# A change to a kernel

A Trainium2 kernel in raw Bass. Each change is traced through the code before it is run; then its result is given, and at the end why.

## The inputs

From the reference program:

~~~python
D_MODEL = 1024
BATCH = 1
SEQ = 512
DEPTH = 1
GRID_W = 64
POOL_WINDOWS = (2, 4, 8, 16)
POOL_WIDTH = D_MODEL // 2
POOL_GROUP = POOL_WIDTH // len(POOL_WINDOWS)
ATTN_HEADS = 8
HEAD_DIM = (D_MODEL // 2) // ATTN_HEADS
ATTN_WIDTH = ATTN_HEADS * HEAD_DIM
MIX_WIDTH = POOL_WIDTH + ATTN_WIDTH
WIN_ROWS_MAX = 8
WIN_COLS = 16
N_EXPERTS = 16
EC_CAPACITY = 2
D_EXPERT = 2 * D_MODEL
PLE_DIM = 256
RMS_EPS = 1e-6
DEPTH_2 = 2
N_A_LAYERS = DEPTH_2 // 2
N_B_LAYERS = DEPTH_2 - N_A_LAYERS
EPS = 1e-6
CHUNK = 128
A_WIDTH = 2 * D_MODEL
A_GROUP_WIDTH = 256
A_GROUPS = A_WIDTH // A_GROUP_WIDTH
HEAD_DIM_2 = 128
DILATED_GROUPS = ((128, 1), (512, 4), (2048, 16))
N_GROUPS = len(DILATED_GROUPS)
Q_HEADS_PER_GROUP = D_MODEL // HEAD_DIM_2
KV_HEADS_PER_GROUP = 2
Q_PER_KV = Q_HEADS_PER_GROUP // KV_HEADS_PER_GROUP
N_Q_HEADS = N_GROUPS * Q_HEADS_PER_GROUP
N_KV_HEADS = N_GROUPS * KV_HEADS_PER_GROUP
B_WIDTH = Q_HEADS_PER_GROUP * HEAD_DIM_2
BAND = 128
def setup_inputs(seed=0):
    out = dict(first_inputs(seed))
    for name, value in second_inputs(seed + 1).items():
        if name != "x":
            out[name + "_2"] = value
    return out
def setup_inputs(seed=0):
    import zlib
    import numpy as np
    out = dict(_drawn_inputs(seed))
    spreads = {}
    factors = {'norm_mix': 4.053,
     'pool_scale': 4.054,
     'q_norm': 8.0,
     'k_norm': 8.0,
     'rpb': 5.334,
     'norm_ffn': 4.328,
     'norm_ple': 8.0,
     'norm_ple_post': 6.953,
     'a_ada_b_2': 8.0,
     'a_norm_g_2': 6.822,
     'a_sgu_g_2': 8.0,
     'a_b_spatial_2': 8.0,
     'kv_ada_b_2': 8.0,
     'kv_norm_g_2': 8.0,
     'k_norm_g_2': 8.0,
     'b_ada_b_2': 8.0,
     'b_norm_g_2': 8.0,
     'b_q_norm_g_2': 8.0}
    for name, (base, spread) in spreads.items():
        noise = np.random.default_rng([zlib.crc32(name.encode()), seed]).standard_normal(out[name].shape)
        drawn = base * np.exp(spread * noise) if base else spread * noise
        out[name] = __import__('jax').numpy.asarray(drawn.astype(out[name].dtype))
    for name, factor in factors.items():
        out[name] = (out[name] * factor).astype(out[name].dtype)
    return out
~~~

## The kernel

This version passes the check below. Parts that the changes do not touch are left out, as marked.

~~~python
from contextlib import ExitStack
import numpy as np
import concourse.bass as bass
from concourse import mybir
P = 128
D = 1024
KD = D // P
S = 512
NT = S // P
HD1, H1 = 64, 8
ROWS, COLS = 8, 64
WIN = 16
NE, CAP, F = 16, 64, 2048
# ... lines 14 to 17 left out
SLAB = 2048
SLAB_E = 2 * SLAB
SLABS_E = 12
RING_E = 9
TURN = 3
ADDS = 8 * NE
# ... lines 24 to 69 left out
def bass_kernel(nc, a, out):
# ... lines 71 to 77 left out
    with ExitStack() as ctx:
# ... lines 79 to 82 left out
        RAW = [at(f"raw{i}", 16 + 8 * i, [P, SLAB]) for i in range(RING)]
        WHI = [at(f"w_hi{i}", 48 + 16 * i, [P, SLAB], F32R) for i in range(2)]
        WLO = [at(f"w_lo{i}", 56 + 16 * i, [P, SLAB], F32R) for i in range(2)]
# ... lines 86 to 89 left out
        E_PLACES = (172, 206.84375, 32, 16, 48, 112, 64, 140, 96)
        WE = [at(f"w_expert{i}", kb, [P, SLAB_E]) for i, kb in enumerate(E_PLACES)]
# ... lines 92 to 123 left out
        PROJ_HI = at("w_proj_hi", 96, [P, SLAB], F32R)
        PROJ_LO = at("w_proj_lo", 104, [P, SLAB], F32R)
        PTOK = at("p_tok", 104, [P, NT, 256])
        WORK = [at(f"topk_work{i}", 132 + 2 * i, [NE, S]) for i in range(2)]
        MASK = at("topk_mask", 136, [NE, S])
        TIES = at("rank_ties", 128, [P, S])
        ABOVE = at("rank_above", 132, [P, SLAB])
        WR = at("w_router_sb", 194.5, [P, KD, P // 4])
        FOLD = at("router_fold", 195.5, [P, NE])
        AFF = at("affinity", 192.5, [P, NT, NE + 1])
        POS = at("position", 193, [P, NT, NE + 1])
# ... lines 135 to 194 left out
        stream, n_of, before = [], {"W": [], "A": []}, {}
# ... lines 196 to 306 left out
        for h in range(2):
            for t in range(NT):
                note(("wout", h, t), "dve")
                for u in ((), (0,), (1,), (2, 3))[t] if h else ():
                    note(("turn", u, 0), "act")
                    note(("turn", u, 1), "dve")
# ... lines 313 to 363 left out
            note(("k2", j), "dve")
            if j in (2, 4):
                note(("k2ss", j // 2 - 1), "act")
        for c in range(KV2):
            note(("vf", c), "act")
            if c == 0:
                note(("k2ss", 2), "act")
        for t in range(NT):
            note(("v12", t), "act")
        for t in range(NT):
            note(("v0", t), "act")
        note_norm(5)
        for g in (1, 2):
            for j in range(H2):
                single = g == 2 and j >= 4
                note(("q2", g, j), "head", (6, 7, 1, 6)[j - 4] if single else
                     ((6, 7), (0, 1), (3, 4))[(4 * (g - 1) + j // 2) % 3][j % 2])
                if (g, j) == (2, 0):
                    note(("q2ss", 1, 3), "act", 5)
                if single and j > 4:
                    note(("q2ss", g, str(j - 1)), "act", 2 + 3 * ((j - 1) % 2))
                elif j in (2, 4, 6):
                    note(("q2ss", g, j // 2 - 1), "act", (2, 5, 2)[j // 2 - 1])
        note(("q2ss", 2, "7"), "act", 5)
        note(("q2", 0, 0), "head", 0)
        PAIRS = [(d, t, h) for d in (1, 0) for t in range(NT) for h in range(0, H2, 2)]
        NU = len(PAIRS)
        Q_STEPS = (H2 - 1) * KD
        def first_step(u):
            return u // 2 * 7 + u % 2 * 4 if u <= 16 else Q_STEPS + 2 * (u - 16) if u <= NU else Q_STEPS + 2 * 16 + 4
        def chunk_of(step):
            return ("q2", 0, 1 + step // KD) if step < Q_STEPS else ("z", (step - Q_STEPS) // KD)
        def starts_in(u):
            return [chunk_of(s) for s in range(first_step(u), first_step(u + 1)) if s % KD == 0]
        def ends_in(u):
            return [chunk_of(s) for s in range(first_step(u), first_step(u + 1)) if s % KD == KD - 1]
        def note_chunk(key):
            note(key, "head" if key[0] == "q2" else "act", key[-1] % 2)
        for u in range(NU + 1):
            if u < NU:
                note(("s", u), "dve", 3 + u % 2)
            if u == 0:
                note(("q2ss", 0, 0), "act", 2)
            for key in ends_in(u - 1) if u else []:
                if key[0] == "q2":
                    note(("q2ss",) + key[1:], "act", 2)
            if u == 18:
                note(("nm_t",), "dve", 2)
            if u == 19:
                note(("l_t",), "dve", 2)
            if u == 20:
                note(("dilated",), "dve", 2)
            if u:
                note(("t", u - 1), "act", 5)
            for key in ends_in(u):
                note_chunk(key)
            if u:
                note(("o", u - 1), "o", 6 + (u - 1) % 2)
        note_chunk(("z", 4))
        note(("w_t",), "dve", 2)
        note(("w_d",), "dve", 5)
        note_chunk(("z", 5))
        Z_STEPS = (3, 3, 3, 3, 2, 2, 0, 0)
        for h in range(H2):
            note(("comb", h), "dve", 3 + h % 2)
            count["lo"] += 1
            if h == 2:
                note_chunk(("z", 6))
            if h == 5:
                note_chunk(("z", 7))
        ring[0] = 5
        for h in range(2):
            for t in range(NT):
                note(("bo", h, t), "dve")
        def bank(key):
            return PS[fills[key][3]]
        def fill_no(key):
            return fills[key][0] + 1
        PS = [ctx.enter_context(nc.psum_tensor(f"bank{i}", [P, 512], F32)) for i in range(8)]
        def sem(name):
# ... lines 444 to 449 stand in the diff
        f_hi, f_lo = sem("split_hi"), sem("split_lo")
        freed = {"act": sem("bank_read_by_act"), "dve": sem("bank_read_by_dve"), "lo": f_lo,
                 "head": sem("head_scaled"), "o": sem("outputs_copied")}
        ada_fold = sem("ada_folded")
        s_const, s_rows, s_x = sem("consts_loaded"), sem("rows_loaded"), [sem(f"x_loaded{t}") for t in range(NT)]
        s_wins, s_ga, s_wp, s_cnt = sem("windows_loaded"), sem("gate_a_bias"), sem("w_pool_loaded"), sem("counts_loaded")
        s_rpb, s_pad, s_bias = sem("rpb_loaded"), sem("rpb_zeroed"), sem("bias_loaded")
        s_init, s_cols, s_csil, s_cexp = sem("dve_init"), sem("cols_ready"), sem("c_silu"), sem("c_exp")
        n_sq, n_ms, n_sqrt, n_rstd, n_xn, n_xa = (sem(x) for x in ("norm_sq", "norm_ms", "norm_sqrt", "norm_rstd", "norm_x", "norm_x_act"))
        h_sq, h_rec = sem("head_sq"), sem("head_rec")
        p_step = sem("pool_step")
        a_nm, a_exp, a_rr, a_nrm = sem("neg_max"), sem("exp_done"), sem("row_rec"), sem("probabilities")
        s_grow, s_late, s_wr, s_p, s_wz = sem("gain_row"), sem("late_loaded"), sem("router_loaded"), sem("p_loaded"), sem("router_padded")
        r_used, k_step, k_exp = sem("router_step"), sem("topk_step"), sem("router_exp")
        s_xr, s_shift = sem("rows_rooted"), sem("logits_shifted")
        x_upd = sem("x_updated")
        s_store = sem("stored")
        m_x, m_xt, m_s, m_h, m_c = (sem(x) for x in ("e_gathered", "e_chosen_turned", "e_sel_turned", "e_hidden_turned", "e_combined"))
        v_silu, v_xg, v_xe, v_st, v_ht, v_y = (sem(x) for x in ("e_silu", "e_rows", "e_chosen", "e_sel_t", "e_hidden_t", "e_y"))
        d_selg, d_sel, d_cur, d_hid, d_add = (sem(x) for x in ("e_selg", "e_sel", "e_cur", "e_hidden", "e_added"))
        g_small, s_ws, s_bs, s_gb = sem("gmlp_step"), sem("w_spatial_loaded"), [sem("b_spatial0"), sem("b_spatial1")], sem("gate_b_bias")
        c_step, c_exp = sem("merge_step"), sem("merge_exp")
        c_mid, d_own, d_dil = sem("merge_sum"), sem("own_rows_weighed"), sem("dilated_rows_weighed")
        kv_full, b_full = sem("kv_norm_scaled"), sem("b_norm_scaled")
        used_by, halves = {}, [0]
        def tm_used(ws, key):
            halves[0] += 1
            used_by[ws[0]] = (half_used, halves[0])
            used_by[ws[1]] = (filled, fill_no(key))
        for i, w in W_IN.items():
            used_by[w] = (filled, fill_no(("in", 2 * i + 1)))
        tm_used(W_V[0], ("v", 3))
        for h in range(2):
            tm_used(W_OUT[h], ("wout", h, 3))
        used_by[W_PROJ] = (filled, fill_no(("proj", 1, 3)))
        for h in range(2):
            tm_used(W_PGATE[h], ("pgate", h, 3))
        for h in range(4):
            tm_used(W_AV[h], ("av", h, 3))
        for g in range(8):
            used_by[W_AU[g]] = (filled, fill_no(("au", g, 1)))
            used_by[W_AZ[g]] = (filled, fill_no(("az", g, 1)))
            if g % 4 == 3:
                for h in range(2):
                    tm_used(W_AO[g // 4][h], ("ao", g // 4, h, 3))
        for g in range(NG):
            used_by[W_K[g]] = (filled, fill_no(("k2", 2 * g + 1)))
        used_by[W_V0] = (filled, fill_no(("vf", 1)))
        tm_used(W_V12, ("v12", 3))
        for g in (1, 2, 0):
            for i in range(4):
                used_by[W_Q[g][i]] = (filled, fill_no(("q2", g, 2 * i + 1)))
        for i in range(4):
            used_by[W_Z[i]] = (filled, fill_no(("z", 2 * i + 1)))
        for h in range(2):
            tm_used(W_BO[h], ("bo", h, 3))
        def w_hi(w):
            return PROJ_HI if w == W_PROJ else WHI[w % 2]
        def w_lo(w):
            return PROJ_LO if w == W_PROJ else WLO[w % 2]
        def slot(n):
            return n % RING
        def down_slab(i):
            return 2 * (i % 2) + i // 2
        def e_last(kb):
            last = NE * SLABS_E - 1
            return last - (last - E_PLACES.index(kb)) % RING_E + 1
        def column_of(x, t, e, n):
            ap = x[:, t, e:e + 1]
            return bass.AP(ap.tensor, ap.offset, [list(ap.ap[0]), [0, n]])
        def raw3(n, k):
            return RAW[slot(n)][:, :].rearrange("p (k n) -> p k n", k=k)
        def tile_of(ap, g, t):
            if g == 0:
                return ap[:, t * P:(t + 1) * P]
            return ap.rearrange("p (i r) -> p r i", r=NT)[:, t, :]
        JOINT, UNSCALED, BY_BOTH = (1, 2, 3), (2,), (3,)
        def small_step(k, t):
            return sum(1 if j in JOINT else NT for j in range(k)) + (1 if k in JOINT else t + 1)
        BY_HALF = (3, 4)
        HALF = (slice(0, CAP), slice(CAP, P))
        SSH = st(38, 4)
        n_half, n_half_ms = sem("norm_first_half"), sem("norm_first_half_ms")
# ... lines 533 to 563 left out
        LGX = at("logits_x", 193.5, [P, NT, NE])
# ... lines 565 to 567 left out
        M8 = FSM[0:NE, 32:40]
        RANK_GE, RANK_GT, RANK_EQ, RANK = FSM[:, 40:44], FSM[:, 44:48], FSM[:, 48:52], FSM[:, 52:56]
        k_rank, k_rank_sum = sem("rank_counted"), sem("rank_summed")
        ONEROW = bass.AP(ONES.ap().tensor, ONES.ap().offset, [[ONES.ap().ap[0][0], NE], [0, S]])
        V_NORMED = 7
        e_sq, v_sq, g_act, x_mul, s_ada, g_mul = sem("e_sq"), sem("v_sq"), sem("gmlp_act"), sem("x_mul"), sem("ada_scaled"), sem("gated_values")
        def k2_finals(pair_final, g):
            pair_final(("k2ss", g), g, [(("k2", 2 * g + x), pcol("k_norm_g_2"), in_order(K2[:, g, x, :], g),
                                         lambda ap: to_order(ap, g)) for x in range(2)])
        def q_no(g, j):
            return 14 + 8 * (1, 2, 0).index(g) + j
        def q2_finals(pair_final, g, i):
            pair_final(("q2ss", g, i), i, [(("q2", g, j), QGS[:, 8 * g + j:8 * g + j + 1], in_order(QB[g][:, j, :], g),
                                            lambda ap: to_order(ap, g)) for j in (2 * i, 2 * i + 1)])
        def q2_final(dve, head_final, g, j):
            head_final(("q2", g, j), ("q2ss", g, str(j) if g else j), q_no(g, j), QGS[:, 8 * g + j:8 * g + j + 1],
                       in_order(QB[g][:, j, :], g), lambda x: to_order(x, g), "head", j % 2 if g else 0)
        block = ctx.enter_context(nc.Block())
        @block.sync
        def _(sp):
            sp.dma_start(CE[:, :], c_early).then_inc(s_const, 16)
            for name, rows in COL_ROWS:
                src = a[name]
                flat = src if len(src.shape) == 1 else src[0]
                for j in range(2 if name in ("q_norm", "k_norm") else 1):
                    n = min(flat.shape[0], rows * P)
                    sp.dma_start(ROWS_IN[COL[name]:COL[name] + rows, j * HD1:j * HD1 + n // rows],
                                 flat[0:n].rearrange("(r c) -> r c", r=rows)).then_inc(s_rows, 16)
            def load(n):
                src, _, _ = stream[n]
                if n >= RING:
                    _, kind, i = stream[n - RING]
                    if kind == "W":
                        sp.wait_ge(lo_ready, i + 1)
                    else:
                        sp.wait_ge(ada_fold, fold_done(i))
                sp.dma_start(raw3(n, src.shape[1]), src).then_inc(loaded[slot(n)], 16)
            wg, wu = (a[x][0].rearrange("e (s p k) f -> e s p (k f)", p=P, k=2) for x in ("w_gate", "w_up"))
            wd = a["w_down"][0].rearrange("e (s p k) d -> e s p (k d)", p=P, k=4)
            def load_expert(e, i, place):
                src = (wg, wu)[i // 4][e, i % 4] if i < 8 else wd[e, down_slab(i - 8)]
                sp.dma_start(WE[place][:, :], src).then_inc(e_loaded[place], 16)
            for n in range(1, N_E - 1):
                load(n)
                if n == 4:
                    sp.dma_start(CW[:, :], c_wins).then_inc(s_wins, 16)
                if n == 10:
                    load_expert(0, 1, 1)
            sp.wait_ge(filled, fill_no(("ot1", 3)))
            sp.dma_start(PTOK[:, :, :], a["p"][0, 0].rearrange("(t p) d -> p t d", p=P)).then_inc(s_p, 16)
            sp.dma_start(CL[:, :], c_late).then_inc(s_late, 16)
            sp.dma_start(QGS, c_steep).then_inc(s_late, 16)
            sp.wait_ge(filled, fill_no(("pool", 3)))
            sp.dma_start(GROW[:, :], bc(a["norm_ffn"], 0, D)).then_inc(s_grow, 16)
            sp.wait_ge(s_wz, 1)
            sp.dma_start(WR[:, :, 0:NE], a["w_router"][0].rearrange("(k p) e -> p k e", p=P)).then_inc(s_wr, 16)
            load(N_E - 1)
            for g in range(RING_E):
                if g == 1:
                    continue
                if g == 2:
                    for n in (N_E - 3, N_E - 2):
                        _, kind, i = stream[n]
                        sp.wait_ge(lo_ready, i + 1) if kind == "W" else sp.wait_ge(ada_fold, fold_done(i))
                if g == 3:
                    _, kind, i = stream[N_E - 4]
                    sp.wait_ge(lo_ready, i + 1) if kind == "W" else sp.wait_ge(ada_fold, fold_done(i))
                    sp.wait_ge(lo_ready, W_PROJ + 1)
                if g == 4:
                    sp.wait_ge(*used_by[W_OUT[1][0]])
                if g == 5:
                    sp.wait_ge(filled, fill_no(("wout", 1, 3)))
                if g == 7:
                    sp.wait_ge(filled, fill_no(("logits",)))
                if g == 8:
                    sp.wait_ge(filled, fill_no(("proj", 1, 3)))
                load_expert(0, g, g)
            with sp.Fori(0, NE // TURN) as turn:
                for q in range(TURN * SLABS_E):
                    sp.wait_ge(e_used, turn * (TURN * SLABS_E) + (q + 1))
                    r = q + RING_E
# ... lines 649 to 655 stand in the diff
                    sp.wait_ge(e_used, e_last(16 + 16 * (slot(n) // 2)))
                if n == N_E + RING:
                    sp.wait_ge(e_used, e_last(140))
                    sp.dma_start(GROW_E[:, :], bc(a["norm_ple_post"], 0, D)).then_inc(s_grow, 16)
                if kind == "W" and i == W_AV[0][0]:
                    sp.wait_ge(d_add, ADDS)
                    sp.dma_start(WS_IN[:, :, :], a["a_w_spatial_2"][0].rearrange("g t s -> t g s")).then_inc(s_ws, 16)
                    sp.dma_start(GATE_A[:, :], bc(a["a_ada_b_2"], 2 * D, D)).then_inc(s_ga, 16)
                    sp.dma_start(GATE_B[:, :], bc(a["b_ada_b_2"], 2 * D, D)).then_inc(s_gb, 16)
                if kind == "W" and i in W_AU:
                    g = W_AU.index(i)
                    if g >= 2:
                        sp.wait_ge(freed["dve"], fills[("am", g - 2, 1)][2])
                    sp.dma_start(BS[g % 2][:, :], bc(a["a_b_spatial_2"], g * P, P)).then_inc(s_bs[g % 2], 16)
                load(n)
            rows_out = out[0].rearrange("(t p) d -> p t d", p=P)
            sp.wait_ge(x_upd, 28)
            sp.dma_start(rows_out[:, :, 0:512], X[:, :, 0:512]).then_inc(s_store, 16)
            for t in range(NT):
                sp.wait_ge(x_upd, 29 + t)
                sp.dma_start(rows_out[:, t, 512:D], X[:, t, 512:D]).then_inc(s_store, 16)
            sp.wait_ge(s_store, 16 * (NT + 1))
        @block.gpsimd
        def _(pool):
            nc.gpsimd.memset(RPB[:, :, :], 0.0).then_inc(s_pad, 1)
            pool.wait_ge(s_pad, 1)
            pool.dma_start(RPB[:, :, WIN:WIN + 31], a["rpb"][0]).then_inc(s_rpb, 16)
            pool.wait_ge(s_rpb, 16)
            for r in range(ROWS):
                pool.dma_start(bass.AP(rpb_wide.tensor, r * H1 * ROWS * 63, [[ROWS * 63, H1], [1, ROWS * 63]]),
                               RPB[:, r:r + ROWS, :].rearrange("h k j -> h (k j)")).then_inc(s_rpb, 16)
            pool.dma_start(rpb_wide[ROWS * H1 * ROWS * 63:].rearrange("(a b) -> a b", a=1), RPB[0:1, 0, 0:16]).then_inc(s_rpb, 16)
            pool.wait_ge(s_rpb, 16 * (ROWS + 2))
            pool.wait_ge(filled, fill_no(("in", 4)))
            for half in range(2):
                pool.dma_start(BIAS[half * 64:(half + 1) * 64, :, :].rearrange("p k j -> p (k j)"),
                               bass.AP(rpb_wide.tensor, 8 * half, [[1, 8], [H1 * ROWS * 63, ROWS], [1, H1 * ROWS * 63]])
                               ).then_inc(s_bias, 16)
            pool.dma_start(WP[:, :, :], a["w_pool"][0].rearrange("g c d -> c g d")).then_inc(s_wp, 16)
            pool.wait_ge(freed["dve"], fills[("a1s", 7, 1)][2])
            n = 0
            for g in range(4):
                if g:
                    pool.wait_ge(p_step, n)
                pool.dma_start(CNT[:, :], bc(c_cnt, g * S, S)).then_inc(s_cnt, 16)
                pool.wait_ge(freed["act"], fills[("in", g)][2])
                cur = UP[:, g, :]
                lo, hi, reach = 0, S + 16, 1
                for k in range(g + 1):
                    nxt = WINS[k % 2][:, :]
                    if n:
                        pool.wait_ge(p_step, n)
                    if k == 0:
                        lo += 1
                        nc.gpsimd.tensor_tensor(nxt[:, lo:hi], cur[:, lo - 1:hi - 1], cur[:, lo:hi],
                                                ALU.add).then_inc(p_step, 1)
                    else:
                        lo, hi = lo + reach, hi - reach
                        nc.gpsimd.tensor_tensor(nxt[:, lo:hi], cur[:, lo - reach:hi - reach],
                                                cur[:, lo + reach:hi + reach], ALU.add).then_inc(p_step, 1)
                        reach *= 2
                    n += 1
                    cur = nxt
                pool.wait_ge(p_step, n)
                pool.wait_ge(s_cnt, 16 * (g + 1))
                mean = WINS[(g + 1) % 2][:, 0:S]
                nc.gpsimd.tensor_tensor(mean, cur[:, 8:8 + S], CNT[:, :], ALU.mult).then_inc(p_step, 1)
                n += 1
                pool.wait_ge(p_step, n)
                nc.gpsimd.tensor_tensor(UP[:, g, 8:8 + S], mean, UP[:, g, 8:8 + S],
                                        ALU.subtract).then_inc(p_step, 1)
                n += 1
            pool.wait_ge(c_step, 5)
            pool.wait_ge(freed["o"], fills[("o", NU - 1)][2])
            for h in range(H2):
                for t in range(NT):
                    nc.gpsimd.tensor_scalar(O2[0][:, h, t, :], O2[0][:, h, t, :], NMX[:, 0, t * H2 + h:t * H2 + h + 1], None,
                                            ALU.mult).then_inc(d_own, 1)
        POOL_STEPS = (3, 7, 12, 18)
        @block.tensor
        def _(pe):
# ... lines 737 to 753 left out
            def norm_by_tiles(k):
                banks = {}
                def turn(chunks, t):
# ... lines 757 to 763 left out
                for t in range(NT - 1):
                    for chunks in (range(0, 4), range(4, KD)):
                        turn(chunks, t)
                    if t:
                        keep_warm(banks[0], NT - 1, 10 if t == 1 else 4)
                for chunks in (range(0, 4), range(4, KD)):
                    turn(chunks, NT - 1)
# ... lines 771 to 803 left out
            def tm_unit(ws, keys, ah, al, f0=None, halves=(0, 1), between=None, ahead=None, by_chunks=False):
                banks = []
                for s in range(2):
# ... lines 807 to 821 left out
                    for t in range(NT):
# ... lines 823 to 827 left out
                        for k in range(4):
# ... lines 829 to 833 left out
                            first, final = s == 0 and k == 0, s == 1 and k == 3
                            mm(b[:, :], a_hi, hi[:, r], start=first, stop=False)
                            mm(b[:, :], a_hi, lo[:, r], start=False, stop=False)
                            last = mm(b[:, :], a_lo, hi[:, r], start=False, stop=final)
# ... lines 838 to 963 left out
            def turn_rows(t):
                pe.wait_ge(*rows_scaled(1, t))
                for x in range(2):
                    b = begin(("turn", t, x))
# ... lines 968 to 987 left out
            for t in range(NT):
# ... lines 989 to 992 left out
                pe.wait_ge(freed["act"], fills[("turn", t, 0)][2])
                pe.wait_ge(freed["dve"], fills[("turn", t, 1)][2])
# ... lines 995 to 1006 left out
                    p_h, p_l = PH[:, k, t * P:(t + 1) * P], PL[:, k, t * P:(t + 1) * P]
                    mm(b[:, :], p_h, hi[:, r], start=(k == 0), stop=False)
                    mm(b[:, :], p_h, lo[:, r], start=False, stop=False)
                    last = mm(b[:, :], p_l, hi[:, r], start=False, stop=(k == 1))
                last.then_inc(filled, 1)
            projected(0, 0)
            b = begin(("logits_t",))
            for t in range(NT):
                if t == 0:
                    pe.wait_ge(freed["act"], fills[("logits",)][2])
                last = mm(b[:, t * NE:(t + 1) * NE], LGT[:, t * P:(t + 1) * P], FOLD[:, :], start=True, stop=True)
            last.then_inc(filled, 1)
            projected(0, 1)
            pe.wait_ge(k_step, 5)
            b = begin(("aff_b",))
            for t in range(NT):
                last = nc.tensor.transpose(b[:, t * P:(t + 1) * P], column_of(AFF, t, 0, P), ident)
            last.then_inc(filled, 1)
            b = begin(("aff_t",))
            for t in range(NT):
                last = nc.tensor.transpose(b[0:NE, t * P:(t + 1) * P], AFF[:, t, 0:NE], ident)
            last.then_inc(filled, 1)
            for i in range(2, 2 * NT):
                projected(i // NT, i % NT)
            def turn_ranks():
                b = begin(("pos_t",))
                for i, (rows, n) in enumerate(((MASK, 1), (WORK[1], 2))):
                    pe.wait_ge(k_step, 5 + 16 + n)
                    for t in range(NT):
                        last = nc.tensor.transpose(b[:, (i * NT + t) * NE:(i * NT + t + 1) * NE], rows[:, t * P:(t + 1) * P],
                                                   ident[0:NE, 0:NE])
                last.then_inc(filled, 1)
            def gather():
                for t in range(NT):
                    for x in range(2):
                        last = mm(PS[5][HALF[x], :], SEL[:, t, :], XNORM[1][:, t, x * 512:(x + 1) * 512],
                                  start=(t == 0), stop=(t == NT - 1), skip_group_check=True)
                last.then_inc(m_x, 1)
            def turn_chosen():
                for c in range(KD // 2):
                    cols = XG[:, c // 2 * 256:(c // 2 + 1) * 256].rearrange("p (j k) -> p k j", k=2)[:, c % 2, :]
                    last = nc.tensor.transpose(PS[6][:, c * P:(c + 1) * P], cols, ident)
                last.then_inc(m_xt, 1)
            def turn_selection():
                for t in range(NT):
                    last = nc.tensor.transpose(PS[7][:, t * P:(t + 1) * P], SELG[:, t, :], ident)
                last.then_inc(m_s, 1)
            def turn_hidden(half):
                for j in range(4):
                    cols = HR[:, half * 512:(half + 1) * 512].rearrange("p (c k) -> p k c", k=4)[:, j, :]
                    last = nc.tensor.transpose(PS[half][:, j * P:(j + 1) * P], cols, ident)
                last.then_inc(m_h, 1)
            def expert_in(place, k, b0):
                for n in range(2):
                    for x in range(2):
                        c0 = k % 2 * F + x * D + n * 512
                        last = mm(PS[b0 + n][HALF[x], :], XE[:, k % 4, HALF[k // 4]], WE[place][:, c0:c0 + 512],
                                  start=(k == 0), stop=(k == KD - 1), skip_group_check=True)
                if k % 2:
                    last.then_inc(e_used, 1)
            def expert_out(place, i):
                q, half = i // 4, i // 2 % 2
                for k in (2 * (i % 2), 2 * (i % 2) + 1):
                    for x in range(2):
                        c0 = k * D + x * 512
                        last = mm(PS[4][HALF[x], :], HT[:, 4 * q + k, HALF[half]], WE[place][:, c0:c0 + 512],
                                  start=(i == 0 and k == 0), stop=(i == 7 and k == 3), skip_group_check=True)
                if i % 2:
                    last.then_inc(e_used, 1)
            def combine(t, base_):
                if t:
                    pe.wait_ge(d_add, base_ + 2 * t)
                for x in range(2):
                    mm(PS[6 + x][:, :], SELT[HALF[x], t * P:(t + 1) * P], Y[HALF[x], :], start=True, stop=True
                       ).then_inc(m_c, 1)
            pe.wait_ge(freed["act"], fills[("proj", 1, 0)][2])
            pe.wait_ge(d_sel, 1)
            pe.wait_ge(s_xr, NT)
            gather()
            pe.wait_ge(freed["dve"], fills[("aff_b",)][2])
# ... lines 1087 to 1099 stand in the diff
                        if n in (16, 20):
                            pe.wait_ge(v_ht, e * 2 + (1 + (n == 20)))
                        expert_out(g % RING_E, n - 16)
                    if n == 0 and not first:
                        pe.wait_ge(v_y, e)
                        pe.wait_ge(v_st, e)
                    if 1 <= n <= 4 and not first:
                        combine(n - 1, e * 8 - 8)
                    if n == 5 and first:
                        turn_ranks()
                    if n == 9:
                        if first:
                            pe.wait_ge(freed["dve"], COUNT_BEFORE_E["dve"])
                        else:
                            pe.wait_ge(d_add, e * 8)
                        pe.wait_ge(d_selg, e + 1)
                        turn_selection()
                    if n == 15:
                        pe.wait_ge(d_sel, e + 2)
                        gather()
                        for half in range(2):
                            pe.wait_ge(d_hid, e * 2 + (half + 1))
                            turn_hidden(half)
                    if n == 18:
# ... lines 1124 to 1132 stand in the diff
            for t in range(NT):
                for x in range(2):
                    mm(PS[2 * t + x][:, :], SELT[HALF[x], t * P:(t + 1) * P], Y[HALF[x], :], start=True, stop=True
                       ).then_inc(m_c, 1)
            def x_turned(chunks):
                for t in range(NT):
                    pe.wait_ge(d_add, ADDS - 8 + max(4, 2 * t + 2))
                    for kc in chunks:
                        b = begin(("norm", 2, kc)) if t == 0 else bank(("norm", 2, kc))
                        last = nc.tensor.transpose(b[:, t * P:(t + 1) * P], X[:, t, kc * P:(kc + 1) * P], ident)
                        if t == NT - 1:
                            last.then_inc(filled, 1)
            def first_gates():
                banks = []
                for s in range(2):
                    w = W_PGATE[0][s]
                    hi, lo = w_hi(w), w_lo(w)
                    pe.wait_ge(hi_ready, w + 1)
                    for n, (x, weights) in enumerate(((AH, hi), (AH, lo), (AL, hi))):
                        if n == 1:
                            pe.wait_ge(lo_ready, w + 1)
                        for kc in range(4 * s, 4 * s + 4):
                            if n != 1:
                                pe.wait_ge(f_lo if n else f_hi, 18 + kc + 1)
                            for t in range(NT):
                                key = ("pgate", 0, t)
                                if s == 0 and n == 0 and kc == 0:
                                    banks.append(begin(key, ends_next=False))
                                last = mm(banks[t][:, :], x[:, kc, t * P:(t + 1) * P], weights[:, kc % 4 * 512:(kc % 4 + 1) * 512],
                                          start=(s == 0 and n == 0 and kc == 0), stop=(n == 2 and kc == KD - 1))
                                if n == 2 and kc == KD - 1:
                                    ends(key)
                                    last.then_inc(filled, 1)
                        if s == 0 and n == 0:
                            x_turned(range(4, KD))
                    if s == 0:
                        last.then_inc(half_used, 1)
            x_turned(range(0, 4))
            for h in range(2):
                if h == 0:
                    first_gates()
                else:
                    tm_unit(W_PGATE[h], [("pgate", h, t) for t in range(NT)], AH, AL)
                if h == 0:
                    pe.wait_ge(s_ws, 16)
                    for i in range(2):
                        b = begin(("ws", i))
                        for g in range(4):
                            last = nc.tensor.transpose(b[:, g * P:(g + 1) * P], WS_IN[:, 4 * i + g, :], ident)
                        last.then_inc(filled, 1)
            keep_busy(("norm", 3, 0), 30)
            norm(3)
            for h in range(4):
                tm_unit(W_AV[h], [("av", h, t) for t in range(NT)], AH, AL, from_lo(26) if h == 0 else None, by_chunks=(h == 0))
                if h == 1:
                    ada_rows(2, ACC2)
                if h == 3:
                    ada_cols(3, ACC2)
            for g in range(8):
                for c in range(2):
                    fm_chunk(W_AU[g], c, ("au", g, c), AH, AL)
                for c in range(2):
                    fm_chunk(W_AZ[g], c, ("az", g, c), AH, AL)
                if g == 0:
                    pe.wait_ge(g_small, V_NORMED)
                for c in range(2):
                    b = begin(("am", g, c))
                    e0 = g * 256 + c * P
                    for t in range(NT):
                        last = mm(b[:, t * P:(t + 1) * P], VV[:, t, e0:e0 + P], WST[:, g, :], start=True, stop=True)
                    last.then_inc(filled, 1)
                if g in (1, 3, 5):
                    ada_cols(4 + g // 2, ACC2)
                if g == 7:
                    ada_rows(7, ACC2)
                if g % 4 == 3:
                    for h in range(2):
                        tm_unit(W_AO[g // 4][h], [("ao", g // 4, h, t) for t in range(NT)], BH, BL,
                                from_lo(34 + 8 * (g // 4)) if h == 0 else None)
            norm_by_tiles(4)
# ... lines 1213 to 1370 left out
        def _(act):
# ... lines 1372 to 1505 left out
            def turned_rows(t):
# ... lines 1507 to 1510 left out
                nc.scalar.copy(XT4[t % 2 * 2], take(("turn", t, 0))[:, :]).then_inc(freed["act"], 1)
# ... lines 1512 to 1525 left out
            for t in range(NT):
                act.wait_ge(filled, fill_no(("turn", t, 1)))
# ... lines 1528 to 1549 left out
            with act.Fori(0, NE) as e:
                act.wait_ge(e_used, e * SLABS_E + 4)
# ... lines 1552 to 1561 left out
                act.wait_ge(e_used, e * SLABS_E + SLABS_E)
# ... lines 1563 to 1736 left out
        def _(dve):
# ... lines 1738 to 1948 left out
            nc.vector.tensor_reduce(FOLD[:, :], ident.rearrange("p (j e) -> p e j", j=4)[:, 0:NE, :], AX.X, ALU.add
# ... lines 1950 to 1952 left out
            def turned_rows(t):
                if t >= 2:
                    dve.wait_ge(r_used, t - 1)
                nc.vector.tensor_copy(XT4[t % 2 * 2 + 1], take(("turn", t, 1))[:, :]).then_inc(freed["dve"], 1)
# ... lines 1957 to 1979 left out
            lg = b[:, 0:NT * NE].rearrange("p (t e) -> p t e", e=NE)
            dve.wait_ge(n_rstd, small_step(1, 0))
            tt(LGX[:, :, :], lg, spread(RSTD, NE), ALU.mult).then_inc(freed["dve"], 1)
# ... lines 1983 to 1985 left out
            tt(LGX[:, :, :], LGX[:, :, :], spread(RMX, NE), ALU.subtract).then_inc(s_shift, 1)
# ... lines 1987 to 1991 left out
            tt(AFF[:, :, 0:NE], LGX[:, :, :], spread(RRC, NE), ALU.mult).then_inc(k_step, 1)
# ... lines 1993 to 2019 left out
            for r in range(CAP // 8):
                left = WORK[r % 2][:, :] if r else take(("aff_t",))[0:NE, :]
# ... lines 2022 to 2033 left out
            nc.vector.tensor_copy(POS[:, :, 0:NE], b[:, 0:NT * NE].rearrange("p (t e) -> p t e", e=NE)).then_inc(k_step, 1)
            dve.wait_ge(k_step, n + 3)
            tt(POS[:, :, 0:NE], b[:, NT * NE:2 * NT * NE].rearrange("p (t e) -> p t e", e=NE), POS[:, :, 0:NE], ALU.mult
# ... lines 2037 to 2043 left out
            def hidden(e):
                dve.wait_ge(e_used, e * SLABS_E + 8)
# ... lines 2046 to 2055 left out
            with dve.Fori(1, NE) as e:
# ... lines 2057 to 2071 left out
            for j in range(8):
                add_combined(j, 8 * NE - 8, PS[j])
# ... lines 2074 to 2267 left out
~~~

## The check

Each version is built for the chip and then run in the instruction-level simulator with its race detector on. The run must end, and the outputs must be finite and agree with the reference within bounds. A version can fail by a data race, a semaphore race, a deadlock, NaN or inf, wrong values, a read of memory that it has not written, or a refusal by the build. The simulator fills memory that was never written with NaN and refuses most reads of bytes that still belong to an earlier tile.

## Change 1, to the kernel above

~~~diff
--- before.py
+++ after.py
@@ -444,6 +444,7 @@
             return ctx.enter_context(nc.semaphore(name))
         loaded = [sem(f"slab_loaded{i}") for i in range(RING)]
         hi_ready, lo_ready = sem("w_hi_ready"), sem("w_lo_ready")
+        e_tail = sem("last_half_slab_loaded")
         half_used, e_used = sem("first_slab_used"), sem("expert_slab_used")
         e_loaded = [sem(f"expert_loaded{i}") for i in range(RING_E)]
         filled = sem("bank_filled")
@@ -649,7 +650,12 @@
                     load_expert(turn * TURN + r // SLABS_E, r % SLABS_E, r % RING_E)
             for g in range(RING_E + NE // TURN * TURN * SLABS_E, NE * SLABS_E):
                 sp.wait_ge(e_used, g - RING_E + 1)
-                load_expert(g // SLABS_E, g % SLABS_E, g % RING_E)
+                if g < NE * SLABS_E - 1:
+                    load_expert(g // SLABS_E, g % SLABS_E, g % RING_E)
+                else:
+                    for x in range(2):
+                        sp.dma_start(WE[g % RING_E][:, x * SLAB:(x + 1) * SLAB],
+                                     wd[NE - 1, down_slab(SLABS_E - 9)][:, x * SLAB:(x + 1) * SLAB]).then_inc(e_tail if x else e_loaded[g % RING_E], 16)
             for n in range(N_E, len(stream)):
                 _, kind, i = stream[n]
                 if n < N_E + RING:
@@ -1087,13 +1093,15 @@
             pe.wait_ge(v_xg, 1)
             turn_chosen()
             pe.wait_ge(freed["act"], COUNT_BEFORE_E["act"])
-            def expert(e, turn, i_e, first=False):
+            def expert(e, turn, i_e, first=False, final=False):
                 for n in range(2 * SLABS_E):
                     g = i_e * SLABS_E + n // 2
                     if n == 0:
                         pe.wait_ge(v_xe, e + 1)
                     if n % 2 == 0:
                         pe.wait_ge(e_loaded[g % RING_E], turn * (16 * TURN * SLABS_E // RING_E) + 16 * (g // RING_E + 1))
+                    if final and n == 2 * SLABS_E - 1:
+                        pe.wait_ge(e_tail, 16)
                     if n < 16:
                         expert_in(g % RING_E, n % 8, 2 * (n // 8))
                     else:
@@ -1124,9 +1132,12 @@
                         pe.wait_ge(v_xg, e + 2)
                         turn_chosen()
             expert(0, 0, 0, first=True)
-            with pe.Fori(0, NE // TURN) as turn:
+            with pe.Fori(0, NE // TURN - 1) as turn:
                 for i_e in range(1, TURN + 1):
                     expert(turn * TURN + i_e, turn, i_e)
+            turn = NE // TURN - 1
+            for i_e in range(1, TURN + 1):
+                expert(turn * TURN + i_e, turn, i_e, final=i_e == TURN)
             pe.wait_ge(v_st, NE)
             pe.wait_ge(v_y, NE)
             pe.wait_ge(v_xe, NE + 1)
~~~

### Trace

1. The hunks, in order.
   - Semaphores: a new `e_tail` is added.
   - Sync queue: slab g = `NE * SLABS_E - 1` becomes two DMAs into column halves of `WE[g % RING_E]`. The first increments `e_loaded[g % RING_E]`, the second `e_tail`.
   - `expert`: a `final` flag is added, with `pe.wait_ge(e_tail, 16)` at n = 23.
   - Tensor loop: `pe.Fori` makes one trip fewer, and the last trip is unrolled with `turn` as a Python integer.

2. Is there a semaphore left for `e_tail`? `RAW` sits at 16 + 8i and `WHI` starts at 48, so RING is 4. The printed `sem(...)` calls, with 4 for `loaded`, 9 for `e_loaded`, 4 for `s_x` and 2 for `s_bs`, come to about 105. The Trainium skill's overview gives 256 per NeuronCore. The omitted ranges could hold a few more, and of the 256 on the core some are reserved. The name is created before both the sync and tensor blocks use it, and it starts at 0.

3. Which slab is split? `RING_E + NE // TURN * TURN * SLABS_E` = 9 + 5·3·12 = 189, so the tail loop runs g = 189, 190, 191. The first two take the old path. For g = 191: 191 = 21·9 + 2, so the place is 2. The old call was `load_expert(15, 11, 2)`, whose source is `wd[15, down_slab(3)]`. The new source is `wd[NE - 1, down_slab(SLABS_E - 9)]` = `wd[15, down_slab(3)]`, and `down_slab(3)` = 2·1 + 1 = 3. The slab is the same.

4. Do the halves cover it? `wd` rows are `(k d)` with k = 4 and d = 1024, so 4096 columns, equal to `SLAB_E` = 2·2048. x = 0 moves columns 0 to 2047 and x = 1 moves 2048 to 4095, with the same slice on both sides. Each is a [128, 2048] fp32 copy with 128 partitions outermost and contiguous 8 KiB rows. The two destinations are disjoint, so their mutual order does not matter. The dtype and queue are as before.

5. Is place 2 free when they are issued? Before either, `sp.wait_ge(e_used, g - RING_E + 1)` waits for 183. Slab 182 is the previous tenant of place 2 (182 = 20·9 + 2). The matmul that ends slab j raises `e_used` to j + 1, since `last.then_inc(e_used, 1)` occurs once per odd n. The value 183 is therefore the completion of the last read of slab 182. Both halves follow that wait.

6. What does the tensor engine wait for at n = 22? With turn = 4 and i_e = 3, g = 3·12 + 11 = 47, and 47 % 9 = 2. The threshold is 4·(16·36 // 9) + 16·(47 // 9 + 1) = 256 + 96 = 352. Place 2 receives slabs 2, 11, ..., 191, which are 22 loads of 16 = 352. The first half supplies the last 16. Had both halves incremented this semaphore, a partial mix could have met the wait; they do not. The previous increment on it, to 336, was awaited before slab 182 was used, so no other DMA in flight can fill the count.

7. Does n = 22 read only the half that has landed? It calls `expert_out(2, 6)`: k in (0, 1), c0 = k·1024 + x·512, reading columns 0 to 2047. That is exactly the first DMA. n = 23 calls `expert_out(2, 7)`: k in (2, 3), columns 2048 to 4095, the second DMA. The new `if final and n == 2 * SLABS_E - 1` tests n == 23 and stands before the `expert_out` call. `e_tail` gets 16 once, from one DMA, and the wait asks for the full 16, which the skill's DMA page requires for data to have landed.

8. Does `final` fall on the right expert? `final=i_e == TURN` is true only for i_e = 3 in the peeled trip, e = 4·3 + 3 = 15. Its n = 23 belongs to global slab 15·12 + 11 = 191. Every other expert takes the full-slab wait.

9. Loop coverage. `Fori(0, 4)` with i_e = 1..3 gives e = 1..12, and the peeled trip gives 13, 14, 15. With `expert(0, 0, 0, first=True)` each expert runs once. For the peeled e = 13, n = 0: g = 12, place 3, threshold 4·64 + 16·2 = 288. Its global slab is 156 = 17·9 + 3, the 18th load, and 18·16 = 288. The middle loop trip turn = 2, i_e = 2, n = 0 has g = 24, place 6, threshold 128 + 48 = 176; its global slab 96 = 10·9 + 6 is the 11th load, 176. Both agree.

10. Do integers work in the non-first branches? `pe.wait_ge(v_y, e)`, `combine(n - 1, e * 8 - 8)`, `d_add` at `e * 8` and `d_sel` at `e + 2` are plain arithmetic. At e = 15 they give 15, 112 as base, 120 and 17, what the old register expression gave. The lines near n = 18 are unchanged and hold the printed `v_xg` wait at `e + 2`.

11. Do the other queues depend on the tensor loop's trip count? The sync loop still makes five trips on absolute `e_used` values, and the activation queue's loop waits on `e * SLABS_E + ...`. Each engine has its own counter, and the tensor stream emits 192 increments as before. A cycle: the second half waits only for 183, which precedes n = 23 of expert 15, so `e_tail` always arrives.

12. Reuse of the bytes. Place 2 lies at 32 KiB, shared with RAW slots 2 and 3. Their first later loads wait `e_last(32)` = 191 − (191 − 2) % 9 + 1 = 192. That value comes from the final matmul of n = 23, issued after both the 352 wait and the `e_tail` wait. The chain covers both DMA writes and the matmul reads, so no overwrite can meet the second half.

13. Does `turn` collide with another name? The `turn` function lives inside `norm_by_tiles` as its own local. The tensor block already bound `turn` through `with ... as turn`, so rebinding it to 4 after the loop is harmless. `turn_rows`, `turn_ranks` and the rest are separate names.

14. Weighing: nothing found fails. The riskiest access is the n = 23 matmuls' read of columns 2048 to 4095 of `WE[2]`, no longer covered by `e_loaded[2]`. The line `pe.wait_ge(e_tail, 16)` closes it, and `e_last(32)` = 192 protects the later reuse. The arithmetic and its order are unchanged, so the values should agree. The forecast is a pass.

Verdict before the run: it passes the check (chance of passing: 95 in 100).

### Result

The version passed the check.

## Why change 1 passed

A near version failed with a semaphore race:

~~~text
SemaphoreRace: PE (I-3279) waits for semaphore $110 expert_loaded2 >= 352, which can be met by SP (I-474) (incremented it to 352) and also by SP (I-475) (incremented it to 368): on hardware the wait may pass after either.
~~~

From that version to this one:

~~~diff
--- before.py
+++ after.py
@@ -445,4 +445,5 @@
         loaded = [sem(f"slab_loaded{i}") for i in range(RING)]
         hi_ready, lo_ready = sem("w_hi_ready"), sem("w_lo_ready")
+        e_tail = sem("last_half_slab_loaded")
         half_used, e_used = sem("first_slab_used"), sem("expert_slab_used")
         e_loaded = [sem(f"expert_loaded{i}") for i in range(RING_E)]
@@ -655,5 +656,5 @@
                     for x in range(2):
                         sp.dma_start(WE[g % RING_E][:, x * SLAB:(x + 1) * SLAB],
-                                     wd[NE - 1, down_slab(SLABS_E - 9)][:, x * SLAB:(x + 1) * SLAB]).then_inc(e_loaded[g % RING_E], 16)
+                                     wd[NE - 1, down_slab(SLABS_E - 9)][:, x * SLAB:(x + 1) * SLAB]).then_inc(e_tail if x else e_loaded[g % RING_E], 16)
             for n in range(N_E, len(stream)):
                 _, kind, i = stream[n]
@@ -1101,5 +1102,5 @@
                         pe.wait_ge(e_loaded[g % RING_E], turn * (16 * TURN * SLABS_E // RING_E) + 16 * (g // RING_E + 1))
                     if final and n == 2 * SLABS_E - 1:
-                        pe.wait_ge(e_loaded[g % RING_E], LAST_LOADED)
+                        pe.wait_ge(e_tail, 16)
                     if n < 16:
                         expert_in(g % RING_E, n % 8, 2 * (n // 8))
@@ -1136,5 +1137,4 @@
                     expert(turn * TURN + i_e, turn, i_e)
             turn = NE // TURN - 1
-            LAST_LOADED = 16 * ((NE * SLABS_E - 1) // RING_E + 2)
             for i_e in range(1, TURN + 1):
                 expert(turn * TURN + i_e, turn, i_e, final=i_e == TURN)
~~~

The change could most easily have broken where slab 191 becomes two DMAs in flight together. Place 2 has received 21 loads, so `e_loaded[2]` stands at 336. The first half takes it to 352, which the tensor queue awaits at n = 22.

In the near version both halves incremented that semaphore, and n = 23 waited for `LAST_LOADED` = 16·(21 + 2) = 368. The message names the wait for 352 and two increments: SP (I-474) to 352 and SP (I-475) to 368. The two DMAs follow the same wait on `e_used` and no wait stands between them, so the wait for 352 may pass without the first half having landed.

Here `.then_inc(e_tail if x else e_loaded[g % RING_E], 16)` leaves only the first half on `e_loaded[2]`. `pe.wait_ge(e_tail, 16)` guards columns 2048 to 4095 before n = 23 reads them; n = 22 reads only columns 0 to 2047.

The rule is in the message, and the Trainium skill's page on DMA bandwidth and descriptors has its hardware ground: two DMAs in flight that share a semaphore can fill each other's counts. The near version's failure on a chip is likely by that page, not run.

The trace in hindsight. The forecast was right. Step 6 decided it: it named the shared-count hazard that the near version then showed, and recounted 352 as 22 loads of 16. Step 7 matched each half to its reads. Recounted, the 183 in step 5, the 288 and 176 in step 9, the 192 in step 12 and the printed semaphore total of about 105 hold. The pass settles, for the checker, the integer `turn` in the peeled trip. Step 2 rested partly on left-out ranges for the semaphore total; the build's acceptance settles that.

To carry over. When one DMA is split into two that are in flight together and consumed separately, check that each half has its own semaphore and that every consumer waits for the half it reads. On a shared semaphore only the full count of both halves tells what has landed; the lower threshold, here 352, does not tell which half has.
